# A change to a kernel

A Trainium2 kernel in raw Bass. Each change is traced through the code before it is run; then its result is given, and at the end why.

## The inputs

From the reference program:

~~~python
D_MODEL = 1024
BATCH = 1
SEQ = 128
DEPTH = 1
DEC_BATCH = 1
DEC_SEQ = 256
PAST_LEN = 128
GRID_W = 64
D_SSM = 512
SSM_GROUP = 16
N_SSM_GROUPS = D_SSM // SSM_GROUP
SSM_STATE = 64
N_DIR = 2
D_GMLP = D_MODEL - D_SSM
GMLP_HEADS = 4
GMLP_HEAD_DIM = D_GMLP // GMLP_HEADS
CHUNK = 128
D_MIX = D_SSM + D_GMLP
D_IN = D_SSM + 2 * D_GMLP
N_EXPERTS = 16
N_EXPERT_GROUPS = 4
EXPERTS_PER_GROUP = N_EXPERTS // N_EXPERT_GROUPS
TOP_K = 2
D_EXPERT = 512
N_MOD = 6
EPS = 1e-6
DT_MIN = 1e-3
DT_MAX = 1e-1
kernel_name = "hybrid_s5_gmlp_grouped_moe_diffusion_step"
~~~

The reference program's inputs, by name, type and shape:

~~~text
x_prompt: float32 [1, 128, 1024]
x_sample: float32 [1, 256, 1024]
c: float32 [1, 1024]
state_ssm_re: float32 [1, 1, 2, 32, 64]
state_ssm_im: float32 [1, 1, 2, 32, 64]
c_ctx: float32 [1024]
norm1_w: float32 [1, 1024]
norm2_w: float32 [1, 1024]
w_mod: float32 [1, 1024, 6144]
b_mod: float32 [1, 6144]
w_in: float32 [1, 1024, 1536]
ssm_a_re: float32 [1, 2, 32, 64]
ssm_a_im: float32 [1, 2, 32, 64]
ssm_log_dt: float32 [1, 2, 32]
ssm_b_re: float32 [1, 2, 32, 64, 16]
ssm_b_im: float32 [1, 2, 32, 64, 16]
ssm_c_re: float32 [1, 2, 32, 16, 64]
ssm_c_im: float32 [1, 2, 32, 16, 64]
ssm_d: float32 [1, 512]
w_glu: float32 [1, 512, 512]
gmlp_ln_w: float32 [1, 512]
gmlp_ln_b: float32 [1, 512]
gmlp_w_s: float32 [1, 4, 128, 128]
gmlp_b_s: float32 [1, 4, 128]
w_out: float32 [1, 1024, 1024]
router_w: float32 [1024, 16]
router_b: float32 [16]
w_gate: float32 [1, 16, 1024, 512]
w_up: float32 [1, 16, 1024, 512]
w_down: float32 [1, 16, 512, 1024]
final_norm_w: float32 [1024]
~~~

## The kernel

This version passes the check below. Parts that the changes do not touch are left out, as marked.

~~~python
from contextlib import ExitStack
import concourse.bass as bass
from concourse import mybir
F32 = mybir.dt.float32
I32 = mybir.dt.int32
U32 = mybir.dt.uint32
ALU = mybir.AluOpType
ACT = mybir.ActivationFunctionType
AX = mybir.AxisListType
P = 128
D = 1024
KD = D // P
DS = 512
NT = 3
# ... lines 15 to 23 left out
NE = 16
DE = 512
PAIRS = 2 * NT * P
HALF = 64
# ... lines 28 to 30 left out
PASSES = 6
# ... lines 32 to 37 left out
class Steps:
# ... lines 39 to 44 left out
    def settle(self, n=None):
        self.eng.wait_ge(self.sem, self.n if n is None else n)
def build(nc, io):
    ctx = ExitStack()
    with ctx:
        sems = {}
        def S(name):
            if name not in sems:
                sems[name] = ctx.enter_context(nc.semaphore(name))
            return sems[name]
# ... lines 55 to 61 left out
        wts = ctx.enter_context(nc.sbuf_tensor("wts", [P, 8], F32))
        src_u = ctx.enter_context(nc.sbuf_tensor("src_u", [P, 8], U32))
        psum = ctx.enter_context(nc.psum_tensor("psum", [P, 8, 512], F32))
        bank = [psum[:, i, :] for i in range(8)]
        def view(off, *dims):
            n = 1
            for x in dims:
                n *= x
            v = arena[:, off:off + n]
            if len(dims) == 2:
                v = v.rearrange("p (a b) -> p a b", a=dims[0])
            if len(dims) == 3:
                v = v.rearrange("p (a b c) -> p a b c", a=dims[0], b=dims[1])
            if len(dims) == 4:
                v = v.rearrange("p (a b c d) -> p a b c d", a=dims[0], b=dims[1], c=dims[2])
            return v
        def slot(s):
            return s * UNIT
        F = 9 * UNIT
        X = view(F, NT, D)
# ... lines 82 to 100 left out
        made = [view(slot(6) + 512 * i, Q, 16) for i in range(4)]
        prod1 = view(F + 10800, Q, 16)
        prod2 = view(F + 11312, Q, 16)
        Bt = view(slot(7), 2, Q, P)
        V = view(slot(5), 2, 32, ROWS)
        turned_re = view(F + 9776, 2, GP, 32)
        turned_im = view(F + 10800, 2, GP, 32)
        def row_pair(f, b):
            step = 32 * ROWS + b - f
            return arena[:, slot(5) + f:slot(5) + f + 2 * step].rearrange("p (d s) -> p d s", d=2)[
                :, :, 0:31 * ROWS + 1:ROWS].rearrange("p d (i g) -> p d i g", i=2)
        prm = slot(6) + 2176
# ... lines 113 to 115 left out
        wsraw = view(slot(2), HEADS, P)
        wsT = view(slot(2) + 512, HEADS, P)
        wout = [view(slot(7), KD, 512), view(slot(8), KD, 512)]
        g1rows = view(F + 6176, 2, D)
        abrows = view(F + 9776, 2, 2, D)
        mrow1 = arena[0:2, slot(8):slot(8) + 2048]
# ... lines 122 to 128 stand in the diff
        hTs = view(F + 3072, KD, READ)
        xs = view(F + 10752, 2, KD, HALF)
        first_rows = view(F + 12544, 512)
        hiddenT = view(F + 11776, 256)
        sg = view(F + 12032, 256)
# ... lines 134 to 145 stand in the diff
            return view(slot(b), 2, KD, DE), view(slot(b + 2), 4, D)
        cur = [F + 14928]
        def small(*dims):
            n = 1
            for x in dims:
                n *= x
            v = view(cur[0], *dims)
            cur[0] += n
            assert cur[0] <= F + 16128
            return v
        ident = small(P)
        vecT = small(P)
# ... lines 158 to 163 stand in the diff
        Tim = small(2, 2, GP)
        dt1, dt2 = small(2, 2, GP), small(2, 2, GP)
        pt1, pt2 = small(2, 2, GP), small(2, 2, GP)
        st = small(32)
# ... lines 168 to 173 left out
        def temp(*dims):
# ... lines 175 to 179 left out
            assert pc[0] <= slot(7)
# ... lines 181 to 198 left out
        modd = nc.dram_tensor("modulation_rows", (6, 2, D), F32, kind="Internal").ap()
# ... lines 200 to 234 left out
        tri = rtemp(P)
        ones = rtemp(P)
        desc = rtemp(NE)
        sig, sel, r1, r2 = (rtemp(NT, NE) for _ in range(4))
        above, equal = (view(F + 14080 + 192 * i, 12, 4, 4) for i in range(2))
        chosen_row = view(F + 14464, NT * NE + NE + 1)
        mk = view(F + 14464, NT, NE)
        before = view(F + 14544, 3 * NE + 1)
# ... lines 243 to 245 left out
        g1, g2, g3, g4 = (rtemp(NT, 4) for _ in range(4))
# ... lines 247 to 253 left out
        sgm = view(slot(6), 4, TOK)
        xtmp = view(F + 6176 + 2048, 512)
        def turn(p, e):
            return e * PASSES + p
# ... lines 258 to 263 stand in the diff
            def prologue_unit(i):
                n = 2 if i < 4 else KD
                sp.dma_start(view(slot(place[i]), n, UNIT // n), units[i][2]).then_inc(unit_sem(i)[0], 16)
            for i in range(2):
                sp.dma_start(dtr[32 * i:32 * i + 32, 0:2],
                             io["ssm_log_dt"][0].rearrange("d (g t) -> (d g) t", t=2)).then_inc(S("dt_in"), 16)
            for i, name in enumerate(("ssm_b_re", "ssm_b_im")):
                sp.dma_start(rawB[32 * i:32 * i + 32, :],
                             io[name][0].rearrange("d (g t) n h -> (d g) (t n h)", t=2)).then_inc(S("b_in"), 16)
            prologue_unit(0)
            prologue_unit(1)
            for i, name in enumerate(("ssm_c_re", "ssm_c_im")):
                sp.dma_start(rawC[32 * i:32 * i + 32, :],
                             io[name][0].rearrange("d (g t) h n -> (d g) (t h n)", t=2)).then_inc(S("c_in"), 16)
# ... lines 278 to 289 left out
            sp.dma_start(lnw, io["gmlp_ln_w"][0].partition_broadcast(P)).then_inc(S("ln_in"), 16)
            sp.dma_start(lnb, io["gmlp_ln_b"][0].partition_broadcast(P)).then_inc(S("ln_in"), 16)
            sp.dma_start(bsr, io["gmlp_b_s"][0].partition_broadcast(P)).then_inc(S("ln_in"), 16)
            sp.wait_ge(S("lk_ready"), 1)
            sp.dma_start(wsraw, io["gmlp_w_s"][0].rearrange("h p q -> p h q")).then_inc(S("ws_in"), 16)
# ... lines 295 to 301 left out
            sp.dma_start(wglu, io["w_glu"][0].rearrange("(k p) n -> p k n", p=P)).then_inc(S("wglu_in"), 16)
# ... lines 303 to 309 left out
            def load_down(j, e):
                sp.dma_start(expert_weights(j)[1].unsqueeze(1), wd[:, bass.ds(e, 1), :, :]).then_inc(S(f"dn_in{j}"), 16)
            def expert_at(place):
                return sp.value_load(exp_i[0:1, place:place + 1], min_val=0, max_val=NE - 1)
            def reload(j, place):
                e = expert_at(place)
                sp.wait_ge(S("gated"), (place - 2) * PASSES)
                load_gate_up(j, e)
                sp.wait_ge(S("downed"), (place - 2) * PASSES + 1)
# ... lines 319 to 332 left out
            sp.wait_ge(S("onehots_done"), 1)
# ... lines 334 to 336 left out
            sp.dma_start(expert_weights(2)[0][:, 0:1], wg[:, bass.ds(third, 1), :, :]).then_inc(S("gu_in2"), 16)
            sp.wait_ge(S("hs_ready"), 12)
            sp.dma_start(expert_weights(2)[0][:, 1:2], wu[:, bass.ds(third, 1), :, :]).then_inc(S("gu_in2"), 16)
# ... lines 340 to 352 stand in the diff
                sp.dma_start(dst, statesT[32 * ri:32 * ri + 32, :]).then_inc(S("out_done"), 16)
            for t in range(NT):
                sp.wait_ge(S("final_done"), t + 1)
                dst = io["out_p"][0] if t == 0 else io["out_s"][0, (t - 1) * P:t * P, :]
                sp.dma_start(dst, X[:, t, :]).then_inc(S("out_done"), 16)
            sp.wait_ge(S("out_done"), 16 * 5)
        @block.tensor
        def _(pe):
            mm, tr = nc.tensor.matmul, nc.tensor.transpose
            pe.wait_ge(S("ident_ready"), 1)
            pe.wait_ge(S("a_in"), 2 * 16)
            tr(bank[6][:, 0:64], arow[0:64, :], ident[0:64, 0:64])
            pe.wait_ge(S("adt_done"), 1)
            tr(bank[6][:, 128:192], adrow[0:64, :], ident[0:64, 0:64]).then_inc(S("acol_ready"), 1)
            pe.wait_ge(S("cond_in"), 2 * 16)
            tr(bank[7][:, 0:16], vrows[0:16, :], ident[0:16, 0:16]).then_inc(S("cond_ready"), 1)
            pe.wait_ge(S("b_in"), 32)
            for h in range(16):
                last = tr(bank[h // 8][:, (h % 8) * 64:(h % 8) * 64 + 64],
                          rawB.rearrange("q (n h) -> q h n", h=16)[:, h, :], ident[0:64, 0:64])
# ... lines 373 to 414 left out
            tr(bank[5][:, 96:160], srow[0:64, :], ident[0:64, 0:64]).then_inc(S("vec_ready"), 1)
# ... lines 416 to 455 left out
            for n in range(16):
                if n >= 4:
                    pe.wait_ge(S("v_copied_a") if n % 2 == 0 else S("v_copied_v"), n // 2 - 1)
                for ri in range(2):
                    for j in range(2):
                        q = 2 * n + j
                        c = (2 * ri + j) * NC
                        for g in range(2):
                            half = slice(HALF * g, HALF * g + HALF)
# ... lines 465 to 569 left out
            tr(bank[3][0:64, 0:P], fin.rearrange("p a b -> p (a b)"), ident[:, :]).then_inc(S("states_ready"), 1)
# ... lines 571 to 599 left out
            mm(bank[3][:, NE:NT * NE + NE + 1], ones[:, :], before, start=False, stop=True).then_inc(S("ranks_ready"), 1)
# ... lines 601 to 611 left out
            def gate_up(j, at, fresh, side=0):
                gu = expert_weights(j)[0]
                pe.wait_ge(S("x_staged"), at + 1)
# ... lines 615 to 620 left out
                last.then_inc(S("gated"), 1)
            def down(j, fresh, turned, evacuated):
                dn = expert_weights(j)[1]
                pe.wait_ge(S(f"dn_in{j}"), fresh * 16)
                pe.wait_ge(S("evacuated"), evacuated + 1)
# ... lines 626 to 633 left out
                last.then_inc(S("downed"), 1)
            def transposes(at):
                pe.wait_ge(S("multiplied"), at + 1)
# ... lines 637 to 639 left out
            def skipped(e, done):
                pe.wait_ge(S("gated"), turn(done, e))
                pe.wait_ge(S("crossed"), turn(done, e))
                pe.wait_ge(S("downed"), turn(done, e))
                pe.sem_inc(S("gated"), PASSES - done)
                pe.sem_inc(S("crossed"), PASSES - done)
                pe.sem_inc(S("downed"), PASSES - done)
            def expert_rest(j, e, use):
                n = pe.value_load(n_i[0:1, bass.ds(e, 1)], min_val=0, max_val=NT * P)
                with pe.If(n > HALF):
                    gate_up(j, turn(1, e), None, 1)
                    down(j, use + 1, turn(1, e), turn(0, e))
                    transposes(turn(1, e))
                    with pe.If(n > P):
                        gate_up(j, turn(2, e), None)
                        down(j, use + 1, turn(2, e), turn(1, e))
                        transposes(turn(2, e))
                        with pe.If(n > P + HALF):
                            with pe.Fori(3, PASSES) as q:
                                gate_up(j, q + turn(0, e), None)
                                down(j, use + 1, q + turn(0, e), q + turn(0, e) + -1)
                                transposes(q + turn(0, e))
                        with pe.Else():
                            skipped(e, 3)
                    with pe.Else():
                        skipped(e, 2)
                with pe.Else():
                    skipped(e, 1)
            pe.sem_inc(S("downed"), 1)
            pe.wait_ge(S("placed"), 1)
            for t in range(NT):
                for b in range(2):
                    for h in range(2):
                        k = 4 * h + 2 * b
                        last = mm(bank[2 + 3 * b][HALF * h:HALF * h + HALF, 0:256], places[:, t, :],
# ... lines 675 to 677 left out
            pe.wait_ge(S("first_held"), 2)
            for kk in range(4):
                last = tr(bank[1 - kk // 2][:, kk % 2 * P:kk % 2 * P + P], first_rows[:, kk * P:kk * P + P], ident[:, :])
            last.then_inc(S("first_sorted"), 1)
# ... lines 682 to 694 stand in the diff
            pe.wait_ge(S("hs_copied_a"), 6)
            pe.wait_ge(S("hs_copied_v"), 6)
            with pe.Fori(0, 5) as i:
                for j in range(SETS):
                    e = i * SETS + j
                    expert_rest(j, e, i)
# ... lines 701 to 716 stand in the diff
            A = nc.scalar.activation
            a = Steps(act, S("act_own"))
            for i, name in enumerate(("ssm_a_re", "ssm_a_im")):
                act.dma_start(arow[32 * i:32 * i + 32, :],
                              io[name][0].rearrange("d (g t) n -> (d g) (t n)", t=2)).then_inc(S("a_in"), 16)
            for r0, src in ((0, io["c_ctx"].rearrange("(k p) -> k p", p=P)),
                            (8, io["c"][0].rearrange("(k p) -> k p", p=P))):
                act.dma_start(vrows[r0:r0 + 8, :], src).then_inc(S("cond_in"), 16)
            for t in range(NT):
                src = io["x_prompt"][0] if t == 0 else io["x_sample"][0, (t - 1) * P:t * P, :]
                act.dma_start(X[:, t, :], src).then_inc(S("x_in"), 16)
            for r0, src in ((16, io["norm1_w"][0].rearrange("(k p) -> k p", p=P)),
                            (24, io["norm2_w"][0].rearrange("(k p) -> k p", p=P)),
                            (32, io["b_mod"][0].rearrange("(k p) -> k p", p=P))):
# ... lines 731 to 743 left out
            A(st[:, 3:6], st[:, 0:3], ACT.Sqrt, bias=epsc[:, 0:1], scale=1.0 / D).then_inc(S("root_done"), 1)
            act.wait_ge(S("rstd_done"), 1)
            for t in range(NT):
                A(xn[:, t, :], X[:, t, :], ACT.Copy, scale=st[:, 6 + t:7 + t]).then_inc(S("xn_done"), 1)
# ... lines 748 to 768 left out
            for k in range(KD):
# ... lines 770 to 774 left out
                A(h1T[:, k, T0[1]:TOK], b[:, T0[1]:TOK], ACT.Identity, bias=modT[:, 0, 1, k:k + 1],
                  scale=aff1[:, 1, k:k + 1]).then_inc(S("h1_done"), 1)
# ... lines 777 to 779 left out
            for n in range(0, 16, 2):
# ... lines 781 to 786 left out
                A(Bt[:, ri, q:q + 4, :], bank[4 + n % 4][:, :].rearrange("p (a b) -> p a b", a=4),
                  ACT.Copy).then_inc(S("bt_copied_a"), 1)
# ... lines 789 to 792 left out
            act.dma_start(modd[5][:, 0:512], mrow5).then_inc(S("modd_in5"), 16)
# ... lines 794 to 818 left out
            def row_half(i):
# ... lines 820 to 826 left out
                if i == 6:
                    act.wait_ge(S("mrow_done"), 7)
                    act.dma_start(modd[m][:, 512:D], mrow[:, c:c + 512]).then_inc(S("modd_in5"), 16)
                elif i % 2 == 1:
                    act.wait_ge(S("mrow_done"), i + 1)
                    act.dma_start(modd[m], mrow[:, c - 512:c + 512]).then_inc(S(f"modd_in{m}"), 16)
# ... lines 833 to 845 left out
            A(wsT.rearrange("p a b -> p (a b)"), bank[4][:, :], ACT.Copy).then_inc(S("ws_copied"), 1)
# ... lines 847 to 857 left out
            act.dma_start(g1rows.rearrange("p a b -> p (a b)"),
                          modd[2].rearrange("s d -> (s d)").partition_broadcast(P)).then_inc(S("g1_in"), 16)
# ... lines 860 to 865 left out
            for i, m in enumerate((4, 3)):
                act.wait_ge(S(f"modd_in{m}"), 16)
                act.dma_start(abrows[:, i].rearrange("p a b -> p (a b)"),
                              modd[m].rearrange("s d -> (s d)").partition_broadcast(P)).then_inc(S("ab_in"), 16)
                if i == 0:
                    act.dma_start(n2rows, io["norm2_w"][0].partition_broadcast(P)).then_inc(S("ab_in"), 16)
            A(warm[:, 1:2], epsc[:, :], ACT.Sqrt)
            def square(t):
# ... lines 874 to 876 left out
                A(st[:, 3 + t:4 + t], st[:, t:t + 1], ACT.Sqrt, bias=epsc[:, 0:1],
                  scale=1.0 / D).then_inc(S("root2_done"), 1)
            def h2_copy(n):
# ... lines 880 to 883 left out
                A(h2T[:, 4 * h:4 * h + 4, t * P:(t + 1) * P],
                  bank[(2, 4, 2)[t] + h][:, :].rearrange("p (a b) -> p a b", a=4),
                  ACT.Copy).then_inc(S("h2t_copied"), 1)
# ... lines 887 to 895 left out
            A(r1.rearrange("p a b -> p (a b)"), bank[7][:, 0:NT * NE], ACT.Exp, scale=-1.0).then_inc(S("exp_done"), 1)
            A(warm[:, 0:1], epsc[:, :], ACT.Silu)
            act.wait_ge(S("first_ready"), 1)
            A(first_rows[:, 0:256], bank[2][:, 0:256], ACT.Copy).then_inc(S("first_held"), 1)
            act.wait_ge(S("first_sorted"), 1)
            A(xs[:, 0].rearrange("p (h k) j -> p h k j", h=2)[:, :, 0:2, :],
              bank[1][:, 0:256].rearrange("p (k h j) -> p h k j", k=2, h=2), ACT.Copy).then_inc(S("first_staged"), 1)
            def gate(at):
                act.wait_ge(S("gated"), at + 1)
                A(sg[:, :], bank[0][:, 0:256], ACT.Silu).then_inc(S("silued"), 1)
            def sorted_copy(t):
                act.wait_ge(S("hs_ready"), 2 * t + 1)
                A(hTs[:, 0:4, t * P:(t + 1) * P], bank[SORT_BANK[t][0]][:, :].rearrange("p (a b) -> p a b", a=4),
# ... lines 909 to 919 stand in the diff
            act.sem_inc(S("evacuated"), 1)
            act.sem_inc(S("written"), 32)
            act.wait_ge(S("pad_sent"), 48)
            def evacuate(y, downed, before, row):
                act.wait_ge(S("downed"), downed + 1)
                A(ystage[:, y, :], bank[4][:, :], ACT.Copy).then_inc(S("evacuated"), 1)
                act.wait_ge(S("evacuated"), before + 2)
                act.wait_ge(S("written"), before * 32 + 32)
                for h in range(2):
                    act.dma_start(ysd[bass.ds(row, HALF), h * 512:h * 512 + 512],
                                  ystage[HALF * h:HALF * h + HALF, y, :]).then_inc(S("written"), 16)
            def skipped(e, done):
                act.wait_ge(S("silued"), turn(done, e))
                act.wait_ge(S("evacuated"), turn(done, e))
                act.sem_inc(S("silued"), PASSES - done)
                act.sem_inc(S("evacuated"), PASSES - done)
                act.sem_inc(S("written"), 32 * (PASSES - done))
            def expert_rest(e, y):
                n = act.value_load(n_i[0:1, bass.ds(e, 1)], min_val=0, max_val=NT * P)
                A(warm[:, 0:1], epsc[:, :], ACT.Silu)
                with act.If(n > HALF):
                    start = act.value_load(off_i[0:1, bass.ds(e, 1)], min_val=0, max_val=PAIRS - HALF)
                    gate(turn(1, e))
                    evacuate(2, turn(1, e), turn(0, e), start)
                    with act.If(n > P):
                        s1 = act.value_load(off_i[0:1, bass.ds(e, 1)], min_val=0, max_val=PAIRS - P)
                        gate(turn(2, e))
                        evacuate(1 - y, turn(2, e), turn(1, e), s1 + HALF)
                        with act.If(n > P + HALF):
                            s2 = act.value_load(off_i[0:1, bass.ds(e, 1)], min_val=0, max_val=PAIRS - P - HALF)
                            for q in range(3, PASSES):
                                gate(turn(q, e))
                                act.wait_ge(S("written"), turn(q - 1, e) * 32 + 32)
                                evacuate(2, turn(q, e), turn(q - 1, e), s2 + (q - 1) * HALF)
                        with act.Else():
                            skipped(e, 3)
                    with act.Else():
                        skipped(e, 2)
                with act.Else():
                    skipped(e, 1)
# ... lines 960 to 990 stand in the diff
            n = act.value_load(n_i[0:1, LAST:LAST + 1], min_val=0, max_val=NT * P)
# ... lines 992 to 997 stand in the diff
                    gate(turn(2, LAST))
                    hold(1)
                    with act.If(n > P + HALF):
                        s1 = act.value_load(off_i[0:1, LAST:LAST + 1], min_val=0, max_val=PAIRS - P - HALF)
                        for q in range(3, PASSES):
                            send(q - 2, s1 + (q - 2) * HALF)
                            gate(turn(q, LAST))
                            hold(q - 1)
                    with act.Else():
                        act.wait_ge(S("silued"), turn(3, LAST))
# ... lines 1008 to 1037 stand in the diff
                a(A(picked[:, t, 0, :], X[:, t, :], ACT.Square, accum_out=st[:, t:t + 1]))
                a.settle()
                A(st[:, 3 + t:4 + t], st[:, t:t + 1], ACT.Sqrt, bias=epsc[:, 0:1],
                  scale=1.0 / D).then_inc(S("root3_done"), 1)
        @block.vector
        def _(dve):
            V_ = nc.vector
            d = Steps(dve, S("dve_own"))
            def v(ins):
                d(ins)
                d.settle()
            tt, ts, stt, cp = V_.tensor_tensor, V_.tensor_scalar, V_.scalar_tensor_tensor, V_.tensor_copy
# ... lines 1050 to 1052 left out
            tt(adrow[0:64, :].rearrange("q (t n) -> q t n", t=2), arow[0:64, :].rearrange("q (t n) -> q t n", t=2),
               dtr[0:64, 0:2].unsqueeze(2).broadcast_to([64, 2, 64]), ALU.mult).then_inc(S("adt_done"), 1)
# ... lines 1055 to 1057 left out
            dve.sem_inc(S("acol_copied"), 1)
# ... lines 1059 to 1068 left out
            ts(sincos_in, sincos_in, lim, -lim, ALU.min, ALU.max).then_inc(S("phase_done"), 1)
# ... lines 1070 to 1161 left out
            for re, im, power in ((Tre, Tim, pw[:, 4]), (T2re, T2im, pw8)):
                one, other = (power[:, i, :].rearrange("p (d g) -> p d g", d=2) for i in range(2))
# ... lines 1164 to 1181 left out
            dve.sem_inc(S("params_done"), 1)
# ... lines 1183 to 1196 left out
            dve.sem_inc(S("v_init"), 1)
# ... lines 1198 to 1247 left out
            def add_out(n):
# ... lines 1249 to 1254 left out
                tt(X[:, t, c], X[:, t, c], xtmp[:, :], ALU.add).then_inc(S("x1_done"), 1)
# ... lines 1256 to 1273 left out
            flat = "p a b -> p (a b)"
# ... lines 1275 to 1305 left out
            stt(mk.rearrange("p t (g e) -> p (t g) e", e=4), beaten, 1.5,
                g3.rearrange(flat).unsqueeze(2).broadcast_to([P, 12, 4]), ALU.is_lt, ALU.mult).then_inc(S("mk_done"), 1)
# ... lines 1308 to 1310 left out
            tt(before[:, 2 * NE + 1:3 * NE + 1], before[:, NE:2 * NE], mk[:, 2, :], ALU.add).then_inc(S("before_done"), 1)
# ... lines 1312 to 1333 left out
            cp(pos_u[:, 0:6], g1.rearrange(flat)[:, 0:6]).then_inc(S("routed"), 1)
# ... lines 1335 to 1343 left out
            off, cnt, place = sel[:, 1, :], row[:, 1:NE + 1], r2[:, 0, :]
# ... lines 1345 to 1362 left out
            def multiply(at):
                dve.wait_ge(S("silued"), at + 1)
# ... lines 1365 to 1368 left out
            def skipped(e, done):
# ... lines 1370 to 1372 left out
                dve.sem_inc(S("x_staged"), PASSES - max(done, 2))
                dve.sem_inc(S("multiplied"), PASSES - done)
                dve.sem_inc(S("turned"), PASSES - done)
            def expert_rest(e):
                n = dve.value_load(n_i[0:1, bass.ds(e, 1)], min_val=0, max_val=NT * P)
                with dve.If(n > HALF):
                    turn_over(turn(1, e))
                    multiply(turn(1, e))
                    with dve.If(n > P):
                        s1 = dve.value_load(off_i[0:1, bass.ds(e, 1)], min_val=0, max_val=PAIRS - P)
                        stage_x(s1 + P)
                        turn_over(turn(2, e))
                        multiply(turn(2, e))
                        with dve.If(n > P + HALF):
                            s2 = dve.value_load(off_i[0:1, bass.ds(e, 1)], min_val=0, max_val=PAIRS - P - HALF)
                            for q in range(3, PASSES):
                                stage_x(s2 + q * HALF)
                                turn_over(turn(q, e))
                                multiply(turn(q, e))
                        with dve.Else():
                            skipped(e, 3)
                    with dve.Else():
                        skipped(e, 2)
                with dve.Else():
                    skipped(e, 1)
            dve.sem_inc(S("turned"), 1)
# ... lines 1399 to 1403 left out
            d(ts(r2[:, 0, :], cnt, float(HALF), None, ALU.is_gt))
            d(ts(r2[:, 1, :], cnt, float(P), None, ALU.is_gt))
            v(ts(r2[:, 2, :], cnt, float(P + HALF), 3.0, ALU.is_gt, ALU.mult))
            v(tt(r2[:, 0, :], r2[:, 0, :], r2[:, 1, :], ALU.add))
            v(tt(r2[:, 0, :], r2[:, 0, :], r2[:, 2, :], ALU.add))
            v(stt(r2[:, 1, :], r2[:, 0, :], float(HALF), off, ALU.mult, ALU.add))
            v(cp(last_i[:, :], r2[:, 1, :]))
            dve.sem_inc(S("int_done"), 1)
            v(tt(picks, chosen, sig.unsqueeze(1).broadcast_to([P, 2, NT, NE]), ALU.mult))
            v(V_.tensor_reduce(g2.rearrange(flat)[:, 0:6], picks.rearrange("p k t e -> p (k t) e"), AX.X, ALU.add))
            pair = g2.rearrange(flat)
            v(tt(q3[:, 0:NT], pair[:, 0:3], pair[:, 3:6], ALU.add))
# ... lines 1416 to 1444 stand in the diff
            dve.wait_ge(S("hs_copied_a"), 1)
            dve.wait_ge(S("hs_copied_v"), 1)
            stage_x(HALF, 1)
            def to_next(e):
                nxt = dve.value_load(off_i[0:1, bass.ds(e + 1, 1)], min_val=0, max_val=PAIRS)
                stage_x(nxt)
                turn_over(turn(PASSES, e))
# ... lines 1452 to 1455 left out
            dve.wait_ge(S("hs_copied_a"), 6)
            dve.wait_ge(S("hs_copied_v"), 6)
            dve.wait_ge(S("pad_done"), 1)
# ... lines 1459 to 1464 stand in the diff
                y0, y1 = picked[:, t, 0, :], picked[:, t, 1, :]
                stt(y0, y1, wts[:, 3 + t:4 + t], y0, ALU.mult, ALU.add).then_inc(S("join_step"), 1)
                dve.wait_ge(S("join_step"), n + 1)
                tt(y0, y0, g2rows[:, min(t, 1), :], ALU.mult).then_inc(S("join_step"), 1)
                dve.wait_ge(S("join_step"), n + 2)
                tt(X[:, t, :], X[:, t, :], y0, ALU.add).then_inc(S("join_step"), 1)
            def skip_last(done):
# ... lines 1472 to 1474 left out
                dve.sem_inc(S("x_staged"), PASSES - max(done, 2))
                dve.sem_inc(S("multiplied"), PASSES - done)
                dve.sem_inc(S("turned"), PASSES - done)
            n = dve.value_load(n_i[0:1, LAST:LAST + 1], min_val=0, max_val=NT * P)
            with dve.If(n > HALF):
                turn_over(turn(1, LAST))
                with dve.If(n > P):
                    s1 = dve.value_load(off_i[0:1, LAST:LAST + 1], min_val=0, max_val=PAIRS - P)
# ... lines 1483 to 1486 left out
                    with dve.If(n > P + HALF):
                        s2 = dve.value_load(off_i[0:1, LAST:LAST + 1], min_val=0, max_val=PAIRS - P - HALF)
                        for q in range(3, PASSES):
                            stage_x(s2 + q * HALF)
                            turn_over(turn(q, LAST))
                            multiply(turn(q, LAST))
# ... lines 1493 to 1527 stand in the diff
            for t in range(NT):
                dve.wait_ge(S("root3_done"), t + 1)
                v(V_.reciprocal(st[:, 6 + t:7 + t], st[:, 3 + t:4 + t]))
                stt(X[:, t, :], X[:, t, :], st[:, 6 + t:7 + t], fnw[:, :], ALU.mult,
                    ALU.mult).then_inc(S("final_done"), 1)
        @block.gpsimd
        def _(pool):
            G = nc.gpsimd
            p = Steps(pool, S("pool_own"))
            def w(ins):
                p(ins)
                p.settle()
            w(G.memset(ident[:, :], 0.0))
            G.affine_select(out=ident[:, :], in_=ident[:, :], compare_op=ALU.not_equal, fill=1.0, base=0,
                            pattern=[[-1, P]], channel_multiplier=1).then_inc(S("ident_ready"), 1)
            for i, name in enumerate(("state_ssm_re", "state_ssm_im")):
                pool.dma_start(srow[32 * i:32 * i + 32, :],
                               io[name][0, 0].rearrange("d (g t) n -> (d g) (t n)", t=2)).then_inc(S("d_in"), 16)
            for t in range(CH):
                pool.dma_start(vrows[80:96, 32 * t:32 * t + 32],
                               io["ssm_d"][0].rearrange("(g h) -> g h", h=32)).then_inc(S("d_in"), 16)
            w(G.memset(side[:, :], 0.0))
            for g in range(2):
                part = slice(64 * g, 64 * g + 64)
                p(G.memset(side[part, g:g + 1], 1.0))
                w(G.memset(side[part, 2 + g:3 + g], -1.0))
            G.memset(h1T[:, :, P:T0[1]], 0.0).then_inc(S("gap_done"), 1)
# ... lines 1555 to 1567 left out
            pool.sem_inc(S("diag_done"), 1)
# ... lines 1569 to 1580 left out
            pool.dma_start(router_w, io["router_w"].rearrange("(k p) n -> p k n", p=P)).then_inc(S("rw_in"), 16)
            pool.dma_start(rbrow, io["router_b"].partition_broadcast(P)).then_inc(S("rw_in"), 16)
# ... lines 1583 to 1587 left out
            G.tensor_copy(desc[:, :], desc_i).then_inc(S("tri_done"), 1)
            pool.wait_ge(S("rw_in"), 32)
            pool.wait_ge(S("ab_in"), 48)
            w(G.tensor_scalar(abrows[:, 0], abrows[:, 0], 1.0, None, ALU.add))
            G.tensor_tensor(abrows[:, 0], abrows[:, 0], n2rows[:, :].unsqueeze(1).broadcast_to([P, 2, D]),
                            ALU.mult).then_inc(S("a2_done"), 1)
            pool.wait_ge(S("a2_done"), 1)
            w(G.memset(earlier[:, :, :], 1.0))
            G.affine_select(out=earlier[:, :, :], in_=earlier[:, :, :], compare_op=ALU.is_gt, fill=0.0, base=0,
                            pattern=[[1, 4], [-1, 4]], channel_multiplier=0).then_inc(S("tri_done"), 1)
            w(G.iota(count_i, [[1, HALF]], base=0, channel_multiplier=0))
            pool.wait_ge(S("a2_done"), 1)
            G.tensor_copy(count_row, count_i).then_inc(S("tri_done"), 1)
            pool.wait_ge(S("h2_done"), 1)
            for i in range(3):
                pool.dma_start(ysd[PAIRS + (i - 1) * P:PAIRS + i * P, :], h2[:, 0, :]).then_inc(S("pad_sent"), 16)
            pool.wait_ge(S("routed"), 1)
            for k in range(2):
                for t in range(NT):
                    pool.indirect_dma_start(
# ... lines 1608 to 1626 stand in the diff
            "w_gate", "w_up", "w_down", "final_norm_w"]
OUTS = [("out_p", (1, 128, 1024)), ("out_s", (1, 256, 1024)), ("out_re", (1, 1, 2, 32, 64)),
        ("out_im", (1, 1, 2, 32, 64))]
def kernel(**inputs):
# ... lines 1631 to 1634 left out
    arrays, io = {}, {}
    for name in IN_NAMES:
        a = np.ascontiguousarray(inputs[name])
        arrays[f"in_{name}"] = a
        io[name] = nc.dram_tensor(f"in_{name}", a.shape, mybir.dt.from_np(a.dtype), kind="ExternalInput").ap()
    for name, shape in OUTS:
        io[name] = nc.dram_tensor(name, shape, F32, kind="ExternalOutput").ap()
    build(nc, io)
    r = run_bass_kernel_spmd(nc, [arrays], core_ids=[0])
    return tuple(r.results[0][name] for name, _ in OUTS)
~~~

## The check

Each version is built for the chip and then run in the instruction-level simulator with its race detector on. The run must end, and the outputs must be finite and agree with the reference within bounds. A version can fail by a data race, a semaphore race, a deadlock, NaN or inf, wrong values, a read of memory that it has not written, or a refusal by the build. The simulator fills memory that was never written with NaN and refuses most reads of bytes that still belong to an earlier tile.

## Change 1, to the kernel above

~~~diff
--- before.py
+++ after.py
@@ -122,7 +122,7 @@
         n2rows = view(F + 13872, D)
         mrow = arena[0:2, slot(2) + 1024:slot(2) + 4096]
         mrow5 = arena[0:2, F + 14384:F + 14896]
-        g2rows = view(slot(0), 2, D)
+        g2rows = view(slot(0) + 6144, 2, D)
         h2 = view(slot(6), NT, D)
         h2T = view(F + 3072, KD, NT * P)
         hsr = view(slot(7), 6, D)
@@ -134,12 +134,11 @@
         hidden = view(F + 12288, 256)
         places = view(F + 12288, NT, HALF)
         ystage = view(F + 12544, 3, 512)
-        picked = view(slot(6), NT, 2, D)
-        fnw = view(slot(1), D)
-        g2halves = view(slot(1) + 1024, 2, 512)
-        late_y = view(slot(2), 2, 2, 512)
-        onehots = view(slot(8) + 2048, 2, NT, P)
-        late_T = view(F + 14080, 2, NT, P)
+        picked = view(slot(0), NT, 2, D)
+        fnw = view(slot(2), D)
+        g2halves = view(slot(2) + 1024, 2, 512)
+        late_y = view(slot(6), 3, 2, 512)
+        late_T = view(slot(2) + 2048, 3, NT, P)
         count_row = view(F + 14848, HALF)
         def expert_weights(j):
             b = (3, 0, 6)[j]
@@ -158,6 +157,7 @@
         sil = small(KD, 2)
         modT = small(2, 2, KD)
         aff1 = small(2, KD)
+        onehots = [view(F + 14080 + 384 * i, NT, P) for i in range(2)] + [view(cur[0], NT, P)]
         Tre = small(2, 2, GP)
         T2re = small(2, 2, GP)
         T2im = small(2, 2, GP)
@@ -258,6 +258,7 @@
         def late_bank(t):
             return psum[:, (1, 5, 0)[t]:(4, 7, 8)[t]:(2, 1, 7)[t], :]
         LAST = NE - 1
+        PREV = NE - 2
         block = ctx.enter_context(nc.Block())
         @block.sync
         def _(sp):
@@ -340,13 +341,6 @@
             load_down(2, third)
             for e in range(SETS, NE):
                 reload(e % SETS, e)
-            sp.wait_ge(S("downed"), 14 * PASSES + 1)
-            sp.dma_start(g2rows.rearrange("p a b -> p (a b)"),
-                         modd[5].rearrange("s d -> (s d)").partition_broadcast(P)).then_inc(S("g2_in"), 16)
-            for h in range(2):
-                sp.dma_start(g2halves[HALF * h:HALF * h + HALF],
-                             modd[5][:, h * 512:h * 512 + 512].partition_broadcast(HALF)).then_inc(S("g2_in"), 16)
-            sp.dma_start(fnw, io["final_norm_w"].partition_broadcast(P)).then_inc(S("fnw_in"), 16)
             sp.wait_ge(S("states_copied"), 1)
             for ri, name in enumerate(("out_re", "out_im")):
                 dst = io[name].rearrange("a b d (g t) n -> (a b d g) (t n)", t=2)
@@ -682,13 +676,7 @@
             pe.wait_ge(S("first_staged"), 1)
             gate_up(0, 0, 1)
             sorted_columns(0)
-            pe.wait_ge(S("onehots_done"), 1)
-            for i in range(2 * NT):
-                last = tr(bank[1 + 2 * (i // 4)][:, (i % 4) * P:(i % 4) * P + P], onehots[:, i // NT, i % NT, :],
-                          ident[:, :])
-            last.then_inc(S("late_ready"), 1)
             transposes(0)
-            pe.wait_ge(S("late_copied"), 2)
             for t in range(1, 6):
                 sorted_columns(t)
             pe.wait_ge(S("int_done"), 1)
@@ -701,16 +689,27 @@
                     gate_up((j + 1) % SETS, turn(0, e + 1), i + (j + 1) // SETS + 1)
                     down(j, i + 1, turn(PASSES, e), turn(PASSES - 1, e))
                     transposes(turn(0, e + 1))
+            def late_part(part, t, h):
+                half = slice(HALF * h, HALF * h + HALF)
+                return mm(late_bank(t)[:, h, :], late_T[half, part, t, :], late_y[half, part, min(t, 1), :],
+                          start=(part == 0), stop=(part == 2))
+            pe.wait_ge(S("onehots_done"), 1)
+            for i in range(3 * NT):
+                last = tr(bank[(1, 3, 7)[i // 4]][:, (i % 4) * P:(i % 4) * P + P],
+                          onehots[i // NT][:, i % NT, :], ident[:, :])
+            last.then_inc(S("late_ready"), 1)
             expert_rest(0, LAST, 5)
             down(0, 6, turn(PASSES, LAST), turn(PASSES - 1, LAST))
-            pe.wait_ge(S("late_copied"), 2)
-            for t in range(NT):
-                for part, ready in ((0, "held_scaled"), (1, "last_scaled")):
-                    pe.wait_ge(S(ready), min(t, 1) + 1)
+            pe.wait_ge(S("late_copied"), 3)
+            for part in range(2):
+                for t in range(NT):
+                    pe.wait_ge(S("held_scaled"), 2 * part + min(t, 1) + 1)
                     for h in range(2):
-                        half = slice(HALF * h, HALF * h + HALF)
-                        last = mm(late_bank(t)[:, h, :], late_T[half, part, t, :],
-                                  late_y[half, part, min(t, 1), :], start=(part == 0), stop=(part == 1))
+                        late_part(part, t, h)
+            for t in range(NT):
+                pe.wait_ge(S("last_scaled"), min(t, 1) + 1)
+                for h in range(2):
+                    last = late_part(2, t, h)
                 last.then_inc(S("late_added"), 1)
         @block.scalar
         def _(act):
@@ -909,11 +908,6 @@
                   ACT.Copy).then_inc(S("hs_copied_a"), 1)
             gate(0)
             sorted_copy(0)
-            act.wait_ge(S("late_ready"), 1)
-            for i in range(2):
-                n = 4 - 2 * i
-                A(late_T.rearrange("p a t c -> p (a t c)")[:, 512 * i:512 * i + n * P], bank[1 + 2 * i][:, 0:n * P],
-                  ACT.Copy).then_inc(S("late_copied"), 1)
             for t in range(1, 6):
                 sorted_copy(t)
             act.wait_ge(S("int_done"), 1)
@@ -960,31 +954,49 @@
             def last_pass(e, y):
                 end = act.value_load(last_i[0:1, bass.ds(e, 1)], min_val=0, max_val=SORTED - HALF)
                 evacuate(y, turn(PASSES, e), turn(PASSES - 1, e), end)
-            with act.Fori(0, 7) as i:
+            with act.Fori(0, 6) as i:
                 for y in range(2):
-                    e = i * 2 + y
-                    expert_rest(e, y)
-                    gate(turn(0, e + 1))
-                    last_pass(e, y)
-            expert_rest(NE - 2, 0)
-            last_pass(NE - 2, 0)
-            gate(turn(0, LAST))
-            def weigh(t, k):
+                    expert_rest(i * 2 + y, y)
+                    gate(turn(0, i * 2 + y + 1))
+                    last_pass(i * 2 + y, y)
+            expert_rest(PREV - 2, 0)
+            gate(turn(0, PREV - 1))
+            last_pass(PREV - 2, 0)
+            expert_rest(PREV - 1, 1)
+            gate(turn(0, PREV))
+            act.wait_ge(S("gated"), turn(0, PREV))
+            act.dma_start(g2rows.rearrange("p a b -> p (a b)"),
+                          modd[5].rearrange("s d -> (s d)").partition_broadcast(P)).then_inc(S("g2_in"), 16)
+            last_pass(PREV - 1, 1)
+            for h in range(2):
+                act.dma_start(g2halves[HALF * h:HALF * h + HALF],
+                              modd[5][:, h * 512:h * 512 + 512].partition_broadcast(HALF)).then_inc(S("g2_in"), 16)
+            act.dma_start(fnw, io["final_norm_w"].partition_broadcast(P)).then_inc(S("fnw_in"), 16)
+            expert_rest(PREV, 0)
+            def gate_last():
+                gate(turn(0, LAST))
+                act.wait_ge(S("downed"), turn(PASSES, PREV) + 1)
+                A(ystage[:, 0, :], bank[4][:, :], ACT.Copy).then_inc(S("evacuated"), 1)
+                act.wait_ge(S("late_ready"), 1)
+                for i in range(3):
+                    n = (4, 4, 1)[i]
+                    A(late_T.rearrange("p a t c -> p (a t c)")[:, 512 * i:512 * i + n * P],
+                      bank[(1, 3, 7)[i]][:, 0:n * P], ACT.Copy).then_inc(S("late_copied"), 1)
+            def weigh(t):
                 act.wait_ge(S(f"picked_in{t}"), 32)
-                A(picked[:, t, k, :], picked[:, t, k, :], ACT.Copy,
-                  scale=wts[:, 3 * k + t:3 * k + t + 1]).then_inc(S("weighed"), 1)
+                A(picked[:, t, 0, :], picked[:, t, 0, :], ACT.Copy, scale=wts[:, t:t + 1]).then_inc(S("weighed"), 1)
             def hold(q):
                 act.wait_ge(S("downed"), turn(q, LAST) + 2)
                 if q == 0:
-                    act.wait_ge(S("written"), 32 * (turn(0, LAST) + 1))
+                    act.wait_ge(S("written"), 32 * turn(PASSES, PREV))
                 else:
                     act.wait_ge(S("late_written"), 32 * q)
-                A(ystage[:, 0, :], bank[4][:, :], ACT.Copy).then_inc(S("evacuated"), 1)
+                A(ystage[:, 1, :], bank[4][:, :], ACT.Copy).then_inc(S("evacuated"), 1)
             def send(q, row):
                 act.wait_ge(S("evacuated"), turn(q, LAST) + 2)
                 for h in range(2):
                     act.dma_start(ysd[bass.ds(row, HALF), h * 512:h * 512 + 512],
-                                  ystage[HALF * h:HALF * h + HALF, 0, :]).then_inc(S("late_written"), 16)
+                                  ystage[HALF * h:HALF * h + HALF, 1, :]).then_inc(S("late_written"), 16)
             def skip_last(done):
                 act.sem_inc(S("silued"), PASSES - done)
                 act.sem_inc(S("evacuated"), PASSES - done)
@@ -992,6 +1004,7 @@
             with act.If(n > HALF):
                 with act.If(n > P):
                     s0 = act.value_load(off_i[0:1, LAST:LAST + 1], min_val=0, max_val=PAIRS - P)
+                    gate_last()
                     gate(turn(1, LAST))
                     hold(0)
                     send(0, s0)
@@ -1008,30 +1021,27 @@
                         act.wait_ge(S("evacuated"), turn(3, LAST))
                         skip_last(3)
                         act.sem_inc(S("late_written"), 32 * 3)
-                    weigh(0, 0)
-                    weigh(1, 0)
-                    weigh(2, 0)
-                    weigh(2, 1)
+                    for t in range(NT):
+                        weigh(t)
                 with act.Else():
                     act.sem_inc(S("late_written"), 32 * 4)
-                    weigh(0, 0)
-                    weigh(1, 0)
+                    gate_last()
+                    weigh(0)
+                    weigh(1)
                     gate(turn(1, LAST))
-                    weigh(2, 0)
-                    weigh(2, 1)
                     hold(0)
                     act.wait_ge(S("silued"), turn(2, LAST))
                     act.wait_ge(S("evacuated"), turn(2, LAST))
                     skip_last(2)
+                    weigh(2)
             with act.Else():
+                act.sem_inc(S("late_written"), 32 * 4)
+                gate_last()
                 act.wait_ge(S("silued"), turn(1, LAST))
                 act.wait_ge(S("evacuated"), turn(1, LAST))
                 skip_last(1)
-                act.sem_inc(S("late_written"), 32 * 4)
-                weigh(0, 0)
-                weigh(1, 0)
-                weigh(2, 0)
-                weigh(2, 1)
+                for t in range(NT):
+                    weigh(t)
             A(warm[:, 2:3], epsc[:, :], ACT.Sqrt)
             for t in range(NT):
                 act.wait_ge(S("x2_done"), t + 1)
@@ -1416,29 +1426,33 @@
             v(V_.reciprocal(st[:, 24:27], q3[:, 0:NT]))
             d(tt(wts[:, 0:3], pair[:, 0:3], st[:, 24:27], ALU.mult))
             v(tt(wts[:, 3:6], pair[:, 3:6], st[:, 24:27], ALU.mult))
-            pos, start, from_held = g1.rearrange(flat)[:, 0:6], r2[:, 1, LAST:LAST + 1], r2[:, 0, 0:1]
-            held_w, last_w, held_at = (g.rearrange(flat)[:, 0:6] for g in (g2, g3, g4))
-            last_at = sel[:, 2, 0:6]
-            v(stt(from_held, start, -float(HALF), off[:, LAST:LAST + 1], ALU.add, ALU.max))
-            d(ts(held_at, pos, from_held, None, ALU.subtract))
-            v(ts(held_w, pos, from_held, None, ALU.is_ge))
-            d(ts(last_w, pos, start, None, ALU.is_ge))
-            v(stt(mk[:, 0, 0:6], held_w, float(PAIRS), pos, ALU.mult, ALU.max))
+            pos, off_last = g1.rearrange(flat)[:, 0:6], off[:, LAST:LAST + 1]
+            start_prev, start_last, from_held = r2[:, 1, PREV:PREV + 1], r2[:, 1, LAST:LAST + 1], r2[:, 0, 0:1]
+            marks, held = r1.rearrange(flat), sig.rearrange(flat)
+            late = marks[:, 36:42]
+            v(stt(from_held, start_last, -float(HALF), off_last, ALU.add, ALU.max))
+            for i, bound in ((18, start_prev), (24, off_last), (30, from_held), (12, start_last)):
+                d(ts(marks[:, i:i + 6], pos, bound, None, ALU.is_ge))
+            d.settle()
+            d(tt(marks[:, 0:6], marks[:, 18:24], marks[:, 24:30], ALU.subtract))
+            v(tt(marks[:, 6:12], marks[:, 30:36], marks[:, 12:18], ALU.subtract))
+            v(tt(late, marks[:, 0:6], marks[:, 30:36], ALU.add))
+            d(tt(held[:, 0:18].rearrange("p (a b) -> p a b", a=3), marks[:, 0:18].rearrange("p (a b) -> p a b", a=3),
+                 wts[:, 0:6].unsqueeze(1).broadcast_to([P, 3, 6]), ALU.mult))
+            d(stt(mk[:, 0, 0:6], late, float(PAIRS), pos, ALU.mult, ALU.max))
+            for part, bound in enumerate((start_prev, from_held, start_last)):
+                d(ts(held[:, 18 + 6 * part:24 + 6 * part], pos, bound, None, ALU.subtract))
+            v(tt(marks[:, 18:24], late, wts[:, 0:6], ALU.mult))
             d(cp(src_u[:, 0:6], mk[:, 0, 0:6]))
-            d(tt(held_w, held_w, wts[:, 0:6], ALU.mult))
-            v(tt(last_w, last_w, wts[:, 0:6], ALU.mult))
-            d(ts(last_at, pos, start, None, ALU.subtract))
-            d(tt(wts[:, 0:6], wts[:, 0:6], held_w, ALU.subtract))
-            v(tt(held_w, held_w, last_w, ALU.subtract))
+            v(tt(wts[:, 0:6], wts[:, 0:6], marks[:, 18:24], ALU.subtract))
             dve.wait_ge(S("tri_done"), 3)
-            counts = count_row.unsqueeze(1).broadcast_to([P, 2, HALF])
-            for part, at, weight in ((0, held_at, held_w), (1, last_at, last_w)):
+            for part in range(3):
                 for t in range(NT):
-                    o = onehots[:, part, t, :].rearrange("p (h j) -> p h j", h=2)
-                    second = tri[:, :].rearrange("p (h j) -> p h j", h=2)
-                    d(ts(o, counts, at[:, t:t + 1], weight[:, t:t + 1], ALU.is_equal, ALU.mult))
-                    v(ts(second, counts, at[:, 3 + t:4 + t], weight[:, 3 + t:4 + t], ALU.is_equal, ALU.mult))
-                    v(tt(o, o, second, ALU.add))
+                    one, two, n = tri[:, 0:HALF], tri[:, HALF:P], 6 * part + t
+                    d(ts(one, count_row, held[:, 18 + n:19 + n], held[:, n:n + 1], ALU.is_equal, ALU.mult))
+                    v(ts(two, count_row, held[:, 21 + n:22 + n], held[:, n + 3:n + 4], ALU.is_equal, ALU.mult))
+                    one, two = (x.unsqueeze(1).broadcast_to([P, 2, HALF]) for x in (one, two))
+                    v(tt(onehots[part][:, t, :].rearrange("p (h j) -> p h j", h=2), one, two, ALU.add))
             dve.sem_inc(S("onehots_done"), 1)
             multiply(0)
             sorted_copy(0)
@@ -1459,6 +1473,11 @@
             with dve.Fori(0, NE - 1) as e:
                 expert_rest(e)
                 to_next(e)
+            def scale_prev():
+                dve.wait_ge(S("g2_in"), 48)
+                dve.wait_ge(S("evacuated"), turn(PASSES, PREV) + 1)
+                for g in range(2):
+                    tt(late_y[:, 0, g, :], ystage[:, 0, :], g2halves[:, g, :], ALU.mult).then_inc(S("held_scaled"), 1)
             def join(t):
                 n = 3 * t
                 dve.wait_ge(S("weighed"), t + 1)
@@ -1493,35 +1512,31 @@
                     with dve.Else():
                         skip_last(3)
                     turn_over(turn(PASSES, LAST))
-                    dve.wait_ge(S("g2_in"), 48)
+                    scale_prev()
                     join(0)
-                    join(1)
                 with dve.Else():
-                    dve.wait_ge(S("g2_in"), 48)
+                    scale_prev()
                     join(0)
                     multiply(turn(1, LAST))
-                    join(1)
                     skip_last(2)
                     turn_over(turn(PASSES, LAST))
             with dve.Else():
+                dve.wait_ge(S("g2_in"), 48)
+                join(0)
                 skip_last(1)
                 turn_over(turn(PASSES, LAST))
-                dve.wait_ge(S("g2_in"), 48)
-                join(0)
-                join(1)
-            dve.wait_ge(S("g2_in"), 48)
+                scale_prev()
             dve.wait_ge(S("evacuated"), turn(PASSES, LAST))
             for g in range(2):
-                tt(late_y[:, 0, g, :], ystage[:, 0, :], g2halves[:, g, :], ALU.mult).then_inc(S("held_scaled"), 1)
+                tt(late_y[:, 1, g, :], ystage[:, 1, :], g2halves[:, g, :], ALU.mult).then_inc(S("held_scaled"), 1)
+            join(1)
             dve.wait_ge(S("downed"), turn(PASSES, LAST) + 1)
             for g in range(2):
-                tt(late_y[:, 1, g, :], bank[4][:, :], g2halves[:, g, :], ALU.mult).then_inc(S("last_scaled"), 1)
+                tt(late_y[:, 2, g, :], bank[4][:, :], g2halves[:, g, :], ALU.mult).then_inc(S("last_scaled"), 1)
+            join(2)
             for t in range(NT):
                 dve.wait_ge(S("late_added"), t + 1)
-                if t < 2:
-                    dve.wait_ge(S("join_step"), 3 * t + 3)
-                else:
-                    dve.wait_ge(S("joined"), 1)
+                dve.wait_ge(S("join_step"), 3 * t + 3)
                 x2 = X[:, t, :].rearrange("p (h c) -> p h c", h=2)
                 tt(x2, x2, late_bank(t), ALU.add).then_inc(S("x2_done"), 1)
             dve.wait_ge(S("fnw_in"), 16)
@@ -1608,19 +1623,15 @@
                         out=hsd, out_offset=bass.IndirectOffsetOnAxis(ap=pos_u[:, 3 * k + t:3 * k + t + 1], axis=0),
                         in_=h2[:, t, :], in_offset=None).then_inc(S("tok_sent"), 16)
             G.memset(hTs[:, :, PAIRS:READ], 0.0).then_inc(S("pad_done"), 1)
-            pool.wait_ge(S("written"), 32 * (turn(0, LAST) + 1))
+            pool.wait_ge(S("written"), 32 * turn(PASSES, PREV))
             pool.wait_ge(S("late_written"), 32 * 4)
+            pool.wait_ge(S("gated"), turn(0, PREV))
             for t in range(NT):
                 for k in range(2):
                     pool.indirect_dma_start(
                         out=picked[:, t, k, :], out_offset=None, in_=ysd,
                         in_offset=bass.IndirectOffsetOnAxis(ap=src_u[:, 3 * k + t:3 * k + t + 1], axis=0)
                     ).then_inc(S(f"picked_in{t}"), 16)
-            pool.wait_ge(S("weighed"), 4)
-            pool.wait_ge(S("g2_in"), 48)
-            w(G.tensor_tensor(picked[:, 2, 0, :], picked[:, 2, 0, :], picked[:, 2, 1, :], ALU.add))
-            w(G.tensor_tensor(picked[:, 2, 0, :], picked[:, 2, 0, :], g2rows[:, 1, :], ALU.mult))
-            G.tensor_tensor(X[:, 2, :], X[:, 2, :], picked[:, 2, 0, :], ALU.add).then_inc(S("joined"), 1)
 IN_NAMES = ["x_prompt", "x_sample", "c", "state_ssm_re", "state_ssm_im", "c_ctx", "norm1_w", "norm2_w", "w_mod",
             "b_mod", "w_in", "ssm_a_re", "ssm_a_im", "ssm_log_dt", "ssm_b_re", "ssm_b_im", "ssm_c_re", "ssm_c_im",
             "ssm_d", "w_glu", "gmlp_ln_w", "gmlp_ln_b", "gmlp_w_s", "gmlp_b_s", "w_out", "router_w", "router_b",
~~~

### Trace

1. Hunks in order.
- g2rows moves to slot(0)+6144. picked moves to slot(0), fnw and g2halves to slot(2), late_y to slot(6) with 3 parts, late_T to slot(2)+2048 with 3 parts.
- onehots becomes three tiles: F+14080, F+14464 and an alias at cur[0] before Tre. PREV = 14.
- Sync loses the g2_in and fnw_in loads, which go to the scalar queue.
- TensorE: the one-hot transposes move behind the expert loop (banks 1, 3, 7), and late products get three parts.
- ScalarE: Fori is cut to 6 trips and unrolled to PREV. New gate_last; hold and send use ystage 1; weigh handles k=0 only.
- VectorE: new masks in r1 and sig, 9 one-hots, scale_prev, join(2).
- GpSimd: waits written 32*90 and gated 84; its join is removed.

2. Slot sizes. `view(slot(b), 2, KD, DE)` is 8192 floats and the down weights are 4096, so UNIT = 4096. Expert 13 uses set 1 (slots 0-2), 14 uses set 2 (slots 6-8), 15 uses set 0 (slots 3-5). picked covers slot(0)+0..6144 and g2rows 6144..8192, ending where slot 2 starts. In slot 2: fnw 0..1024, g2halves 1024..2048, late_T 2048..3200. late_y takes 3072 of slot 6. Nothing overlaps.

3. Are expert 13's weights dead? g2rows is issued after `gate(turn(0, PREV))`, gated >= 85, so all 84 earlier gate/up passes are complete. Pool waits gated 84 before writing picked. g2halves and fnw follow last_pass(13), which waited downed >= 85, that is the initial 1 plus 84 passes. late_T is written after downed 91. late_y part 0 waits evacuated 91, which follows downed 91 and so every use of expert 14's gate weights. reload stops at e = 15 in set 0, so no later load lands in slots 0-2.

4. Does the scalar queue see modd[5] written? The modd_in5 waits are in left-out lines. The removed sync hunk held none. The second half's source, mrow in slot 2, had to be free before expert 1's down weights landed there, and those loads reach ScalarE through PE's gated/downed counts. The deciding line is unseen; no wait on it was removed.

5. The onehots[2] alias. turned_re to turned_im is 1024 = 2*GP*32, so GP = 16 and each small(2,2,GP) is 64. The tile's 384 floats cover Tre, T2re, T2im, Tim, dt1, dt2 exactly and stop at pt1, leaving st untouched. These are SSM tables, finished before routing as far as printed lines show. onehots[1] starts on chosen_row and mk. `d(cp(src_u[:, 0:6], mk[:, 0, 0:6]))` is followed by a v() that settles every earlier own instruction, so mk may be overwritten.

6. Mask hazards. from_held is settled before use. The four is_ge are settled by `d.settle()`. marks 0:6 is settled by the next v. The held product reads wts and is settled by the v writing marks 18:24, before wts is reduced. That v overwrites marks 18:24, last read by the subtraction settled two steps earlier. r1 and sig have 48 columns; use reaches 42 and 36. Indices: part 2, t 2 gives n = 14, position 32 and 35, weight 14 and 17. All inside.

7. Mask values. Part 0 is [start_prev, off_last), part 1 [from_held, start_last), part 2 the rest. For n_prev = 100, start_prev = off+64 < off_last. For n_prev = 0 the mask is empty. For n_prev = 200 the factor is 5, start_prev = off+320 passes off_last, and the difference gives -1 for some of expert 15's rows. Is that reached? 768 pairs over 16 experts average 48; a count of 193 to 319 is needed on expert 14 exactly. Whether that place can hold so many is decided in left-out lines; if it can, it is a weakness. Late rows gather row PAIRS, written by pad_sent, with weight 0.

8. Counts. evacuated starts at 1. After expert_rest(14) it is 1+89 = 90; gate_last's copy makes 91, which scale_prev and `down` need. written starts at 32; after expert_rest(14) it is 32*90 = 2880, as pool and hold(0) wait. For n_last <= 64: evacuated 91+5 = 96 meets `turn(PASSES, LAST)`. For 65..128: 91+1+4 = 96. late_written: 128 by sem_inc, one send plus 96, or four sends above 192.

9. ystage reuse. gate_last writes ystage 0, last sent by expert 12's final pass or expert 13's pass 1. last_pass(13) waited written 32*84, covering both. hold(0) writes ystage 1 after 2880, so expert 13's final send and any send by 14 have landed. When n_last <= 64, ystage 1 holds expert 13's finite rows and part 1 weights are zero.

10. Deadlock? n_last <= 64: gate_last does gate(90) and silued 91; VectorE's multiply(90) lets transposes(90) pass; PE then gives late_ready (onehots_done came early); ScalarE copies, then weighs. Pool needs only written, late_written and gated 84. VectorE join(0) waits weighed 1, which needs nothing later from VectorE. For 65..128: join(0) precedes multiply(turn(1)); ScalarE weighs 0 and 1 before gate(turn(1)), no cycle. For more than 128, late_written comes from sends before weigh, and VectorE joins after its multiplies. All close.

11. PSUM. Are banks 1, 3, 7 idle when transposed into? The old code put transposes in 1 and 3 while gate_up(0) awaited multiply(0), and ran transposes(0) before waiting late_copied, so 1 and 3 hold neither gate/up nor hidden transposes. Bank 7 is less clear: expert_rest(LAST) could write it before late_copied if gate_up used it. Lines 615 to 620 and 637 to 639 are left out, so nothing decides this.

12. Late accumulation. Each of the six banks opens with start at part 0, then adds parts 1 and 2; each h has its own bank, so no second start clears one. Row halves 0 and 64 never share a bank. `late_copied` 3 precedes overwriting 1, 3, 7. Bank 0 was read by the last silu and multiply, both before the final down. held_scaled 1, 2, 3, 4 match waits 2*part+min(t,1)+1.

13. Join. join(2) raises join_step to 9; the final add waits 3t+3 = 9. y1 is read by VectorE after weighed, which follows picked_in 32 for both rows. Removed waits on weighed 4 and joined go with the removed pool code.

14. Weighing. No certain fault is found. The riskiest new access is the bank 7 transpose with pass 1 of expert 15 next on PE, followed by picked over expert 13's weights, which `pool.wait_ge(S("gated"), turn(0, PREV))` closes. Remaining risks are bank 7, an unseen late user of the aliased small tiles, and n_prev above 192, if that place can hold so many. The forecast is a pass.

Verdict before the run: it passes the check (chance of passing: 77 in 100).

### Result

The version passed the check. It also gave the right result on a Trainium2 chip.

## Why change 1 passed

A near version deadlocked:

~~~text
DeadlockException: Deadlock detected!
simulate(): machine quiescent with 15 timeline(s) still parked — deadlock:
  Core 0: PE waits for ACT, ACT waits for PE.
  The program has branches, so an instruction said to be still to come may never run.
  Core 0: PE is stuck at I-1672 (EventSemaphore, just before kernel.py:602): late_copied (Sem211) is 0 and must be >= 2. ACT I-3893 (Activation,
~~~

From that version to this one:

~~~diff
--- before.py
+++ after.py
@@ -678,5 +678,4 @@
             sorted_columns(0)
             transposes(0)
-            pe.wait_ge(S("late_copied"), 2)
             for t in range(1, 6):
                 sorted_columns(t)
~~~

The place that could most easily have broken is the order between TensorE and ScalarE around `late_ready` and `late_copied`. The change moves the one-hot transposes, and their `last.then_inc(S("late_ready"), 1)`, behind TensorE's expert loop. ScalarE's copies move into `gate_last`, after `act.wait_ge(S("late_ready"), 1)`. TensorE may therefore wait on `late_copied` only after it has issued the transposes. The new code does so: `pe.wait_ge(S("late_copied"), 3)` follows them and `down(0, 6, ...)`, and the early `pe.wait_ge(S("late_copied"), 2)` after `transposes(0)` is deleted.

The near version differs by that one line. Its message shows TensorE stuck with `late_copied (Sem211) is 0 and must be >= 2`, and ScalarE waiting for TensorE. ScalarE needs later TensorE work to get past the expert passes and to reach its `late_copied` increments, while TensorE cannot leave the early wait, so the cycle is closed. The message is cut off before it names ScalarE's semaphore; the printed order makes the `hs_ready` wait of `sorted_copy(1)` likely, since `gate_up(0, 0, 1)` and `sorted_columns(0)` come before the early wait and `sorted_columns(1)` comes behind it.

In the kernel before this change the same wait was sound, because the transposes preceded `transposes(0)` and ScalarE's copies followed `sorted_copy(0)`. The rule comes from the code and the message: each engine's wait must come after its own increment on which the other engine's answer depends.

The trace in hindsight. Step 10 decided it: `late_ready` needs nothing that ScalarE does later. It never names the deleted `late_copied` wait, so the guarding edit was left unlisted.

Step 9, "expert 13's pass 1": that pass is stored one turn later. Buffer 0 is used at `turn(2, e)` through `evacuate(1 - y, ...)` with y = 1. The wait of 32*84 still covers it. Also, "holds expert 13's finite rows" fails when expert 14 has over 128 rows, since it then writes ystage 1.

Steps 4 and 11 rested on left-out lines, and step 5 partly did. The pass settles those doubts for this run only. Step 7's arithmetic recounts correctly for 193 to 319 rows on expert 14; whether that place can hold so many is decided in left-out lines. This change brings that mask into the passing version; such routing was not run.

To carry over. When a producer block and its ready increment move later on one engine, check that every wait on the consumer's answer moves behind them too, and that the old early wait is gone.
